# A change to a kernel

A Trainium2 kernel in Tile. Each change is traced through the code before it is run; then its result is given, and at the end why.

## The inputs

From the reference program:

~~~python
D_MODEL = 1024
BATCH = 1
SEQ = 256
DEPTH = 1
HEAD_DIM = 64
SCALE = HEAD_DIM ** -0.5
EPS = 1e-6
NEG = -1e30
DIL_PAIRS = ((128, 1), (512, 4), (2048, 16))
N_DIL_GROUPS = len(DIL_PAIRS)
HEADS_A = 8
WIDTH_A = N_DIL_GROUPS * HEADS_A * HEAD_DIM
OUT_A = HEADS_A * HEAD_DIM
ROT_DIM_A = HEAD_DIM // 4
THETA_PARTIAL = 500000.0
HEADS_B_Q = 8
HEADS_B_KV = 2
WIDTH_B_Q = HEADS_B_Q * HEAD_DIM
WIDTH_B_KV = HEADS_B_KV * HEAD_DIM
OUT_B = WIDTH_B_Q
Q_BLOCK = 128
GRID_W = 64
THETA_AXIAL = 10000.0
N_BRANCHES = 2
IN_COLS = 3 * WIDTH_A + WIDTH_B_Q + 2 * WIDTH_B_KV + N_BRANCHES * D_MODEL
N_EXPERTS = 32
TOP_K = 4
D_FF = 1024
SWIGLU_LIMIT = 7.0
SWIGLU_ALPHA = 1.702
EXPERT_BLOCK = 128
DEPTH_2 = 2
N_MIXERS = 3
GDN_DK = 128
GDN_DV = 128
GDN_HEADS = D_MODEL // GDN_DK
GDN_CONV = 4
GDN_CHUNK = 64
GDN_QK = GDN_HEADS * GDN_DK
GDN_V = GDN_HEADS * GDN_DV
GDN_IN = 2 * GDN_QK + 2 * GDN_V + 2 * GDN_HEADS
MOBA_DH = 128
MOBA_HEADS = D_MODEL // MOBA_DH
MOBA_BLOCK = 256
def setup_inputs(seed=0):
    out = dict(first_inputs(seed))
    for name, value in second_inputs(seed + 1).items():
        if name != "x":
            out[name + "_2"] = value
    return out
def setup_inputs(seed=0):
    import zlib
    import numpy as np
    out = dict(_drawn_inputs(seed))
    spreads = {}
    factors = {'qn_a': 3.053,
     'kn_a': 5.092,
     'qn_b': 3.459,
     'b_gate_up': 4.705,
     'b_down': 5.343,
     'a_norm_g_2': 22.807}
    for name, (base, spread) in spreads.items():
        noise = np.random.default_rng([zlib.crc32(name.encode()), seed]).standard_normal(out[name].shape)
        drawn = base * np.exp(spread * noise) if base else spread * noise
        out[name] = jnp.asarray(drawn.astype(out[name].dtype))
    for name, factor in factors.items():
        out[name] = (out[name] * factor).astype(out[name].dtype)
    return out
~~~

## The kernel

This version passes the check below. Parts that the changes do not touch are left out, as marked.

~~~python
import math
from contextlib import ExitStack
import numpy as np
import concourse.bass as bass
import concourse.tile as tile
from concourse import mybir
from concourse.bass import ds
from concourse._compat import with_exitstack
F32 = mybir.dt.float32
F32R = mybir.dt.float32r
I32 = mybir.dt.int32
U32 = mybir.dt.uint32
AF = mybir.ActivationFunctionType
OP = mybir.AluOpType
AX = mybir.AxisListType
D = 1024
S = 256
NE = 32
NEG = -1e30
RING = 8
ALPHA = (2 * 2) ** 0.25
def bcast(ap, n):
    return bass.AP(tensor=ap.tensor, offset=ap.offset, ap=[[0, n]] + [list(x) for x in ap.ap])
class Ring:
    def __init__(self, nc, pool, plan, depth):
        self.nc, self.pool, self.plan, self.depth = nc, pool, plan, depth
        self.tiles, self.at, self.freed = [], 0, 0
    def _load(self):
        i = len(self.tiles)
        if i >= len(self.plan):
            return
        shape, parts = self.plan[i]
        t = self.pool.tile([128, 2048], F32, name="ring")
        n = int(np.prod(shape))
        v = t[:, :n]
        if len(shape) == 2:
            v = v.rearrange("p (a b) -> p a b", a=shape[0])
        elif len(shape) == 3:
            v = v.rearrange("p (a b c) -> p a b c", a=shape[0], b=shape[1])
        for dst, src in parts:
            self.nc.sync.dma_start(dst(v), src)
        self.tiles.append(v)
    def prime(self):
        while len(self.tiles) < min(self.depth, len(self.plan)):
            self._load()
    def get(self):
        v = self.tiles[self.at]
        self.tiles[self.at] = None if False else v
        self.at += 1
        return v
    def free(self):
        self.freed += 1
        self._load()
@with_exitstack
def kernel_body(ctx: ExitStack, tc: tile.TileContext, a, out, dbg=None):
# ... lines 56 to 58 left out
    P = nc.NUM_PARTITIONS
    cst = ctx.enter_context(tc.tile_pool(name="cst", bufs=1))
    ringp = ctx.enter_context(tc.tile_pool(name="ringp", bufs=RING))
    split = ctx.enter_context(tc.tile_pool(name="split", bufs=3))
    psum = ctx.enter_context(tc.tile_pool(name="psum", bufs=2, space=bass.MemoryType.PSUM))
    plan = []
    same = lambda v: v
    def cols(w, k0, nk, c0, n):
        return w[k0 * 128:(k0 + nk) * 128, c0:c0 + n].rearrange("(k p) c -> p k c", p=128)
    w_in = a["w_in"]
    def plan_cols(w, c0, n=512, nk=8, per=4):
        for k in range(0, nk, per):
            plan.append(((per, n), [(same, cols(w, k, per, c0, n))]))
    plan_cols(w_in, 4608)
    plan_cols(w_in, 5120, 256, 8, 8)
    for hp in range(4):
        for g in range(3):
            for k in range(0, 8, 4):
                plan.append(((4, 384), [(same, cols(w_in, k, 4, (hp * 3 + g) * 384, 384))]))
    plan_cols(w_in, 5376)
    plan_cols(w_in, 5376 + 512)
# ... lines 80 to 96 left out
    ZG = ((Z0 + 672, 368), (Z0, 336), (Z0 + 336, 336))
# ... lines 98 to 105 left out
    def plan_ffn(i):
        w13, w2 = a["f_w13"][i], a["f_w2"][i]
        for j in range(11):
            plan_cols(w13, j * 256, 256, 8, 8)
            plan_cols(w13, 2816 + j * 256, 256, 8, 8)
        plan_cols(w2, 0, 1024, 22, 2)
# ... lines 112 to 118 left out
    ring = Ring(nc, ringp, plan, RING)
    def const(name, shape, src, eng=nc.scalar):
        t = cst.tile(shape, F32, name=name)
        eng.dma_start(t, src)
        return t
    b1 = ctx.enter_context(ExitStack())
    res = b1.enter_context(tc.tile_pool(name="res1", bufs=1))
    wk = b1.enter_context(tc.tile_pool(name="wk1", bufs=2))
    xp = wk.tile([128, 2, D], F32, name="big8", bufs=1)
# ... lines 128 to 131 left out
    maskA = res.tile([128, 2, 512], F32)
    nc.scalar.dma_start(maskA, a["c_mask_a"].rearrange("(t p) k -> p t k", p=128))
    rope_a = res.tile([128, 2, 3, 16], F32)
    nc.scalar.dma_start(rope_a[:, :, 0:2, :], a["c_rope_a"].rearrange("(t p) (c d) -> p t c d", p=128, c=2))
    rope_b = res.tile([128, 2, 2, 64], F32)
    nc.scalar.dma_start(rope_b, a["c_rope_b"].rearrange("(t p) (c d) -> p t c d", p=128, c=2))
    gqk_a = res.tile([128, 2, 3, 64], F32)
    nc.scalar.dma_start(gqk_a[:, 0], bcast(a["qn_a"], 128))
    nc.scalar.dma_start(gqk_a[:, 1], bcast(a["kn_a"], 128))
    gqk_b = res.tile([128, 2, 64], F32)
# ... lines 142 to 145 left out
    ones = cst.tile([128, 128], F32)
# ... lines 147 to 151 left out
    mhalf = cst.tile([128, 32], F32)
    nc.gpsimd.memset(mhalf, -0.5)
    def rsqrt(dst, src, scale, eps):
        n = dst.shape[-1]
        nc.gpsimd.tensor_scalar(dst, src, scale, eps, op0=OP.mult, op1=OP.add)
        nc.gpsimd.tensor_tensor(dst, dst, mhalf[:, :n], op=OP.pow)
    def f32(ap):
        return ap.bitcast(F32)
    class Halves:
        def __init__(self, n_tiles, unit, ahead=2):
            self.left, self.unit, self.ahead = n_tiles, unit, ahead
            self.q, self.cur, self.pos = [], None, 0
        def _emit(self):
# ... lines 165 to 172 left out
            wh = split.tile([128, 1024], F32R, name="wh")
            wl = split.tile([128, 1024], F32R, name="wl")
# ... lines 175 to 187 left out
        def get(self):
            while len(self.q) <= self.ahead and self._emit():
                pass
            return self.q.pop(0)
    def dense_tok(ps, xh, xl, hv, nk, n, unit, k0=0, first=True, last=True):
        for k in range(nk):
            if k % unit == 0:
                wh, wl = hv.get()
            for t in range(2):
                hs = xh[:, k0 + k, t * 128:(t + 1) * 128]
                ls = xl[:, k0 + k, t * 128:(t + 1) * 128]
                u = k % unit
                o = ps[:, t, :n]
                nc.tensor.matmul(o, hs, wh[:, u], start=first and k == 0, stop=False)
                nc.tensor.matmul(o, hs, wl[:, u], start=False, stop=False)
                nc.tensor.matmul(o, ls, wh[:, u], start=False, stop=last and k == nk - 1)
    def transposed(dst_fn, src, nd, evac):
        for k in range(0, nd, 2):
            pt = psum.tile([128, 2, 256], F32, name="tp")
            for kk in range(2):
                for t in range(2):
                    nc.tensor.transpose(pt[:, kk, t * 128:(t + 1) * 128],
                                        src[:, t, (k + kk) * 128:(k + kk + 1) * 128], ident)
            evac(k, pt)
    ss = wk.tile([128, 24], F32, name="ss")
    sq = wk.tile([128, 2, 512], F32, name="sq", bufs=1)
    hT_h = res.tile([128, 8, S], F32R)
    hT_l = res.tile([128, 8, S], F32R)
    rs = wk.tile([128, 24], F32, name="rs")
# ... lines 217 to 222 left out
    def evac_h(k, pt):
        for kk in range(2):
            nc.scalar.activation(hT_h[:, k + kk], pt[:, kk], AF.Copy, scale=g_mix[:, k + kk:k + kk + 1])
            nc.vector.scalar_tensor_tensor(hT_l[:, k + kk], pt[:, kk], g_mix[:, k + kk:k + kk + 1],
                                           f32(hT_h[:, k + kk]), op0=OP.mult, op1=OP.subtract)
    transposed(None, hx, 8, evac_h)
    def qk_a(ps, which, dstT):
        q = wk.tile([128, 2, 6, 64], F32, name="qn")
        gain = gqk_a[:, which, :, None, :].to_broadcast([128, 3, 2, 64])
        n = 384
        sqt = wk.tile([128, 2, 512], F32, name="sq", bufs=1)
        nc.scalar.activation(sqt[:, :, :n], ps[:, :, :n], AF.Square)
        s_ = wk.tile([128, 24], F32, name="ss")
        r_ = wk.tile([128, 24], F32, name="rs")
# ... lines 237 to 245 left out
        tmp = wk.tile([128, 2, 6, 16], F32, name="rtmp")
# ... lines 247 to 252 left out
        for g0, ng in ((0, 2), (2, 1)):
            pt = psum.tile([128, 2, 256], F32, name="tp")
# ... lines 255 to 259 left out
    def qk_b(ps, which, dstT, nh):
        q = wk.tile([128, 2, 8, 64], F32, name="tmp4")[:, :, :nh]
        n, nb = nh * 64, nh // 2
        sqt = wk.tile([128, 2, 512], F32, name="sq", bufs=1)
        nc.scalar.activation(sqt[:, :, :n], ps[:, :, :n], AF.Square)
        s_ = wk.tile([128, 24], F32, name="ss")
        r_ = wk.tile([128, 24], F32, name="rs")
# ... lines 267 to 275 left out
        tmp = wk.tile([128, 2, 8, 64], F32, name="tmp4")[:, :, :nh]
# ... lines 277 to 285 left out
        for b0 in range(0, nb, 2):
            pt = psum.tile([128, 2, 256], F32, name="tp")
# ... lines 288 to 293 left out
    oA_h = res.tile([128, 4, S], F32R)
    oA_l = res.tile([128, 4, S], F32R)
    oB_h = res.tile([128, 4, S], F32R)
    oB_l = res.tile([128, 4, S], F32R)
    QA, KA, VA = {}, {}, {}
    def att_a(hp):
        q, k, v = QA[hp], KA[hp], VA[hp]
        Pm, PT = {}, {}
        def scores(h, t):
            sc = psum.tile([128, 512], F32, name="sc")
# ... lines 304 to 309 left out
            pm = wk.tile([128, 512], F32, name="pm", bufs=4)
            mx = wk.tile([128, 4], F32, name="mx", bufs=4)
# ... lines 312 to 318 left out
        def flip(h):
            pt = wk.tile([128, 8, 128], F32, name="pt")
            for half in range(2):
                tp = psum.tile([128, 4, 128], F32, name="tp")
# ... lines 323 to 331 left out
        def pv(h, o):
            pt = PT[h]
            oo = o[64 * h:64 * h + 64]
            vs = lambda g, t: v[:, t, g, 64 * h:64 * h + 64]
            pq = pt.rearrange("p (b t) k -> p b (t k)", t=2)
            nc.tensor.matmul(oo, vs(0, 0), pq[:, 0], start=True, stop=False, skip_group_check=True)
            nc.tensor.matmul(oo, vs(0, 1), pq[:, 1], start=False, stop=False, skip_group_check=True)
            for g in (1, 2):
                for t in range(2):
                    nc.tensor.matmul(oo[:, t * 128:(t + 1) * 128], vs(g, t), pt[:, 2 + 2 * g + t],
                                     start=False, stop=(g == 2), skip_group_check=True)
# ... lines 343 to 348 left out
        o = psum.tile([128, 256], F32, name="sc")
# ... lines 350 to 353 left out
    def att_b(b):
        Pm, PT = {}, {}
        def scores(x):
            sc = psum.tile([128, 2, 256], F32, name="sc")
# ... lines 358 to 360 left out
            pm = wk.tile([128, 2, 256], F32, name="pm", bufs=4)
            mx = wk.tile([128, 8], F32, name="mxb", bufs=4)
# ... lines 363 to 371 left out
        def flip(x):
            tp = psum.tile([128, 2, 256], F32, name="tp")
            for kt in range(2):
                for t in range(2):
                    nc.tensor.transpose(tp[:, kt, t * 128:(t + 1) * 128], Pm[x][:, t, kt * 128:(kt + 1) * 128], ident)
            pt = wk.tile([128, 8, 128], F32, name="pt")[:, :4].rearrange("p (a b) c -> p a (b c)", a=2)
            nc.vector.tensor_copy(pt, tp)
            PT[x] = pt
# ... lines 380 to 383 left out
        o = psum.tile([128, 256], F32, name="sc")
# ... lines 385 to 390 left out
    qB = res.tile([128, 4, S], F32)
    kB = res.tile([128, 1, S], F32)
    vB = res.tile([128, 2, 128], F32)
    ps = psum.tile([128, 2, 512], F32, name="mm")
    dense_tok(ps, hT_h, hT_l, Halves(2, 2), 8, 512, 2)
    qk_b(ps, 0, qB, 8)
    ps = psum.tile([128, 2, 512], F32, name="mm")
# ... lines 398 to 401 left out
    for hp in range(4):
        QA[hp] = wk.tile([128, 3, S], F32, name="qa")
        KA[hp] = wk.tile([128, 3, S], F32, name="ka")
        VA[hp] = wk.tile([128, 2, 3, 128], F32, name="va")
        for g in range(3):
            ps = psum.tile([128, 2, 512], F32, name="mm")
# ... lines 408 to 414 left out
    gb = wk.tile([128, 2, D], F32, name="big8", bufs=1)
    nc.gpsimd.dma_start(gb.rearrange("p a b -> p (a b)"), bcast(a["b_gate"], 128))
    acc = cst.tile([128, 2, D], F32)
    merged = acc
    sig = {}
    def gates(br):
        hv = Halves(4, 2)
        for c in range(2):
            ps = psum.tile([128, 2, 512], F32, name="mm")
            dense_tok(ps, hT_h, hT_l, hv, 8, 512, 2)
            sig[c] = wk.tile([128, 2, 512], F32, name="tmp4")
            nc.vector.tensor_tensor(sig[c], ps, gb[:, br, None, c * 512:(c + 1) * 512].to_broadcast([128, 2, 512]),
                                    op=OP.add)
            nc.scalar.activation(sig[c], sig[c], AF.Sigmoid)
    def branch(br, oh, ol):
        hv = Halves(2, 2)
        for c in range(2):
            ps = psum.tile([128, 2, 512], F32, name="mm")
            dense_tok(ps, oh, ol, hv, 4, 512, 2)
            m = merged[:, :, c * 512:(c + 1) * 512]
            if br == 0:
                nc.vector.tensor_tensor(m, ps, sig[c], op=OP.mult)
            else:
                nc.vector.tensor_tensor(sig[c], ps, sig[c], op=OP.mult)
                nc.vector.tensor_tensor(m, m, sig[c], op=OP.add)
# ... lines 440 to 444 left out
    def evac_m(k, pt):
        for kk in range(2):
            nat = pt[:, kk].rearrange("p (r j i) -> p i j r", r=4, j=4)
            v = lambda t: t[:, k + kk].rearrange("p (i j r) -> p i j r", j=4, r=4)
            nc.scalar.activation(v(mT_h), nat, AF.Copy)
            nc.vector.tensor_tensor(v(mT_l), nat, v(f32(mT_h)), op=OP.subtract)
    transposed(None, merged, 8, evac_m)
    xn = wk.tile([128, 2, D], F32, name="big8", bufs=1)
    nc.scalar.dma_start(xn, a["x"].rearrange("(t p) d -> p t d", p=128))
    hv = Halves(4, 2)
    for c in range(2):
        ps = psum.tile([128, 2, 512], F32, name="mm")
# ... lines 457 to 464 left out
    mres = b2.enter_context(tc.tile_pool(name="mres", bufs=1))
    mp = b2.enter_context(tc.tile_pool(name="mp", bufs=2))
    g_ffn_row = mres.tile([128, D], F32)
    nc.gpsimd.dma_start(g_ffn_row, bcast(a["norm_ffn_row"], 128))
    bgu = mres.tile([128, NE * 16], F32)
    nc.gpsimd.dma_start(bgu, a["b_gate_up"])
    b_down = mres.tile([NE, D], F32)
    nc.gpsimd.dma_start(b_down, a["b_down"])
    x1T = mp.tile([128, 8, S], F32, name="big8", bufs=1)
    def evac_x1(k, pt):
        nc.scalar.activation(x1T[:, k:k + 2], pt, AF.Copy)
    transposed(None, acc, 8, evac_x1)
    lp = psum.tile([128, 2, NE], F32, name="sc")
# ... lines 478 to 480 left out
    ssm = mres.tile([128, 2], F32)
    rsm = mres.tile([128, 2], F32)
    sqm = mp.tile([128, 2, 512], F32, name="ysb")
# ... lines 484 to 486 left out
    lg = mres.tile([128, 2, NE], F32)
    mx8 = mres.tile([128, 2, 8], F32)
    ix8 = mres.tile([128, 2, 8], U32)
    ixf = mres.tile([128, 2, 8], F32)
# ... lines 491 to 495 left out
    oh = mres.tile([128, 2, 4, NE], F32)
# ... lines 497 to 499 left out
    sel = mres.tile([128, 2, NE], F32)
    nc.vector.tensor_reduce(sel, oh.rearrange("p t j e -> p t e j"), axis=AX.X, op=OP.add)
    rkp = psum.tile([128, 3, NE], F32, name="sc")
# ... lines 503 to 507 left out
    rk = mres.tile([128, 2, NE], F32)
    nc.vector.scalar_tensor_tensor(rk, rkp[:, :2], 1.0, sel, op0=OP.add, op1=OP.mult)
    nc.vector.tensor_scalar(rk, rk, -1.0, None, op0=OP.add)
    cmax = mres.tile([128, 1], F32)
    cmaxi = mres.tile([128, 1], I32)
    nc.vector.tensor_reduce(cmax, rkp[:, 2], axis=AX.X, op=OP.max)
    nc.vector.tensor_copy(cmaxi, cmax)
    g4 = mres.tile([128, 2, 4], F32)
    gsum = mres.tile([128, 4], F32)
# ... lines 517 to 521 left out
    gm = mres.tile([128, 2, NE], F32)
# ... lines 523 to 525 left out
    h2 = mp.tile([128, 2, D], F32, name="big8", bufs=1)
    h2_h = mres.tile([128, 2, D], F32R)
    h2_l = mres.tile([128, 2, D], F32R)
# ... lines 529 to 532 left out
    gmT = mres.tile([NE, S], F32)
    tp = psum.tile([128, 2, 128], F32, name="tp")
# ... lines 535 to 537 left out
    for t in range(2):
        for n in range(2):
            o = psum.tile([128, 512], F32, name="tp")
# ... lines 541 to 543 left out
    def gather(rks, n, xe):
        ps = mp.tile([128, 2, n, 64], F32R, name="psel%d" % n)
# ... lines 546 to 549 left out
        for k in range(0, 8, 2):
            tp = psum.tile([128, 2, 256], F32, name="tp")
# ... lines 552 to 558 left out
    def gate_up(x, wt, bias):
        ps = psum.tile([128, 2, 512], F32, name="mm")
# ... lines 561 to 567 left out
        gu = mp.tile([128, 2, 512], F32, name="gu")
        act = mp.tile([128, 8, 64], F32, name="act", bufs=3)
        for n in range(2):
            nc.scalar.activation(gu[:, n], ps[:, n], AF.Copy)
            tp = psum.tile([128, 4, 128], F32, name="tp")
            for j in range(4):
                nc.tensor.transpose(tp[:, j], gu[:, n, j * 128:(j + 1) * 128], ident)
            g = mp.tile([128, 4, 64], F32, name="g")
            u = mp.tile([128, 4, 64], F32, name="u")
            sg = mp.tile([128, 4, 64], F32, name="sg")
# ... lines 578 to 586 left out
    def combine(y, rks, gms, rows):
        g = mp.tile([128, 2, 128], F32, name="gsel")
# ... lines 589 to 592 left out
        tp = psum.tile([128, 2, 128], F32, name="tp")
        for t in range(2):
            nc.tensor.transpose(tp[:rows, t], g[:, t, :rows], ident)
        gT = mp.tile([128, 2, 128], F32, name="gT")
        nc.vector.tensor_copy(gT[:rows], tp[:rows])
        for t in range(2):
            for n in range(2):
                o = psum.tile([128, 512], F32, name="sc")
# ... lines 601 to 604 left out
    with tc.If(most > 64):
        with tc.For_i(0, NE, 1) as e:
            rke = mp.tile([128, 2, 1], F32, name="rke", bufs=1)
            gme = mp.tile([128, 2, 1], F32, name="gme", bufs=1)
            be = mp.tile([128, 16], F32, name="be", bufs=1)
# ... lines 610 to 612 left out
            for w in range(1, 4):
                rkw = mp.tile([128, 2, 1], F32, name="rkw")
                nc.vector.tensor_scalar(rkw, rke, -64.0 * w, None, op0=OP.add)
                xe = mp.tile([128, 8, 64], F32, name="xe1", bufs=1)
                gather(lambda t: rkw[:, t], 1, xe)
                def wt(k):
                    if k is None:
                        return None
                    w_ = mp.tile([128, 2048], F32, name="big8", bufs=1)
                    nc.sync.dma_start(w_, a["w_gate_up"][ds(e, 1), k * 128:(k + 1) * 128, :]
                                      .rearrange("a p f -> p (a f)"))
                    return w_
                act = gate_up(lambda k: xe[:, k], wt, be)
                ps = psum.tile([128, 2, 512], F32, name="mm")
                for k in range(8):
                    w_ = mp.tile([128, 2048], F32, name="big8", bufs=1)
# ... lines 629 to 633 left out
                y = mp.tile([128, 2, 512], F32, name="ysb")
                nc.scalar.activation(y[:64], ps[:64], AF.Copy)
                combine(y, lambda t, h: rkw[:, t], lambda t, h: gme[:, t], 64)
    def free_ring(k):
        if k is None:
            ring.free()
            return None
        return ring.get()
    for e in range(0, NE, 2):
        if e % 4 == 0:
            xe = mp.tile([128, 8, 256], F32, name="xe")
# ... lines 645 to 649 left out
        ps = psum.tile([128, 2, 512], F32, name="mm")
# ... lines 651 to 660 left out
        y = mp.tile([128, 2, 512], F32, name="ysb")
# ... lines 662 to 667 left out
    r2 = ctx.enter_context(tc.tile_pool(name="r2", bufs=1))
    xT_h = r2.tile([128, 8, S], F32R)
    xT_l = r2.tile([128, 8, S], F32R)
    res_t = acc
    lncol = r2.tile([128, 4, 2, 8], F32)
    nc.gpsimd.dma_start(lncol, a["c_ln_cols"].rearrange("p (l c k) -> p l c k", l=4, c=2))
    def evac_plain(k, pt):
        nc.scalar.activation(xT_h[:, k:k + 2], pt, AF.Copy)
        nc.vector.tensor_tensor(xT_l[:, k:k + 2], pt, f32(xT_h[:, k:k + 2]), op=OP.subtract)
    transposed(None, res_t, 8, evac_plain)
    def dense_feat(ps, hv, nf, unit, k):
        wh, wl = hv.get()
        for u in range(unit):
            for f in range(nf):
                c = slice(f * 128, (f + 1) * 128)
                o = ps[:, f]
                first = k + u == 0 and f % 2 == 0
                nc.tensor.matmul(o, wh[:, u, c], xT_h[:, k + u], start=first, stop=False, skip_group_check=True)
                nc.tensor.matmul(o, wl[:, u, c], xT_h[:, k + u], start=False, stop=False, skip_group_check=True)
                nc.tensor.matmul(o, wh[:, u, c], xT_l[:, k + u], start=False, stop=k + u == 7, skip_group_check=True)
    def layer_norm(ln, pool, want_T=True):
        x = res_t
        gb = pool.tile([128, 2048], F32, name="lnrow", bufs=1)
        nc.gpsimd.dma_start(gb, bcast(a["c_ln_rows"][ln], 128))
        gb = gb.rearrange("p (a b) -> p a b", a=2)
        st = pool.tile([128, 2, 2, 6], F32, name="bnst")
        mv = pool.tile([128, 2, 2], F32, name="bnmv")
        rstd = pool.tile([128, 2], F32, name="lnrs")
# ... lines 696 to 702 left out
        if want_T:
            def evac(k, pt):
                for kk in range(2):
                    gc_, bc_ = lncol[:, ln, 0, k + kk:k + kk + 1], lncol[:, ln, 1, k + kk:k + kk + 1]
                    full = pool.tile([128, S], F32, name="lnfull")
                    nc.scalar.activation(xT_h[:, k + kk], pt[:, kk], AF.Identity, scale=gc_, bias=bc_)
                    nc.vector.tensor_scalar(full, pt[:, kk], gc_, bc_, op0=OP.mult, op1=OP.add)
                    nc.vector.tensor_tensor(xT_l[:, k + kk], full, f32(xT_h[:, k + kk]), op=OP.subtract)
# ... lines 711 to 714 left out
    def out_proj(oh, ol):
        hv = Halves(4, 2)
        for c in range(2):
            ps = psum.tile([128, 2, 512], F32, name="mm")
            dense_tok(ps, oh, ol, hv, 8, 512, 2)
            s_ = slice(c * 512, (c + 1) * 512)
            nc.vector.scalar_tensor_tensor(res_t[:, :, s_], res_t[:, :, s_], ALPHA, ps, op0=OP.mult, op1=OP.add)
    def ffn(i, ln, last):
        with tc.tile_pool(name="ff1_%d" % i, bufs=1) as fr, tc.tile_pool(name="ff2_%d" % i, bufs=2) as fw:
            aT_h = fr.tile([128, 22, S], F32R)
            aT_l = fr.tile([128, 22, S], F32R)
            hv = Halves(22, 4)
            for j in range(11):
                ps = psum.tile([128, 2, 2, 256], F32, name="mm")
# ... lines 729 to 731 left out
                s_ = fw.tile([128, 2, 256], F32, name="silu")
# ... lines 733 to 737 left out
            pss = [psum.tile([128, 2, 512], F32, name="mm") for _ in range(2)]
# ... lines 739 to 753 left out
    def gdn():
        with tc.tile_pool(name="gd1", bufs=1) as gr, tc.tile_pool(name="gd2", bufs=2) as gw:
            conv = gr.tile([128, 8, 3, 4], F32)
            nc.gpsimd.dma_start(conv, a["a_conv"].rearrange("p (h f j) -> p h f j", h=8, f=3))
            dtb = gr.tile([128, 8], F32)
            nc.gpsimd.dma_start(dtb, bcast(a["a_dt_bias"], 128))
            alog = gr.tile([128, 8], F32)
            nc.gpsimd.dma_start(alog, bcast(a["a_a_log"], 128))
            ng = gr.tile([128, 1], F32)
            nc.gpsimd.dma_start(ng, a["a_norm_g"])
            cmask = gr.tile([128, 128], F32)
            nc.gpsimd.dma_start(cmask, a["c_causal"])
            upper = gr.tile([128, 128], F32)
            nc.gpsimd.dma_start(upper, a["c_upper"])
            lev = gr.tile([128, 7, 128], F32)
            nc.gpsimd.dma_start(lev, a["c_levels"].rearrange("p (l c) -> p l c", l=7))
            O = gr.tile([128, 2, D], F32)
            ba = gr.tile([128, 2, 16], F32)
            def zproj(groups, ba=None):
                hv = Halves(2 * len(groups), 2)
                for i, (c0, n) in enumerate(groups):
                    ps = psum.tile([128, 2, 512], F32, name="mm")
                    dense_tok(ps, xT_h, xT_l, hv, 8, n, 2)
                    nz = min(n, Z0 + D - c0)
                    if ba is not None:
                        nc.vector.tensor_copy(ba, ps[:, :, nz:n])
                    z = gr.tile([128, 2, 352], F32, name="z%d" % (0 if ba is not None else 1))[:, :, :nz]
                    nc.scalar.activation(z, ps[:, :, :nz], AF.Silu)
                    yield c0 - Z0, z
            z0 = next(zproj(ZG[:1], ba))
            sm = lambda nm: gr.tile([128, 2, 8], F32, name=nm)
            beta, x_, ax, e_, u_, d_, i0, g_ = [sm("gs%d" % i) for i in range(8)]
            bl, al = ba[:, :, 0:8], ba[:, :, 8:16]
            V = nc.vector
# ... lines 788 to 805 left out
            gp = psum.tile([128, 3, 8], F32, name="sc")
# ... lines 807 to 809 left out
            gc_ = gr.tile([128, 3, 8], F32)
            V.tensor_copy(gc_, gp)
            eg1 = gr.tile([128, 8], F32)
            kd0 = gr.tile([128, 8], F32)
# ... lines 814 to 816 left out
            dT = gr.tile([128, 8, 2, 128], F32)
            egR = gr.tile([128, 8, 128], F32)
            for t in range(2):
                for h0 in (0, 4):
                    rp = psum.tile([128, 4, 128], F32, name="sc")
                    for h in range(4):
                        nc.tensor.matmul(rp[:, h], g_[:, t, h0 + h:h0 + h + 1].to_broadcast([128, 128]), upper,
                                         start=True, stop=True)
                    for h in range(4):
# ... lines 826 to 831 left out
            cs = [slice(0, 128), slice(128, 256)]
            T4 = [(hh, t) for hh in range(2) for t in range(2)]
            def project(p):
                qkv = gw.tile([128, 2048], F32, name="big")[:, :1536].rearrange("p (a b c) -> p a b c", a=2, b=3)
                for hh in range(2):
                    h = 2 * p + hh
                    ps = psum.tile([128, 4, 256], F32, name="mm")
                    for k in range(0, 8, 2):
                        dense_feat(ps, hv, 3, 2, k)
                    for f in range(3):
                        w_ = lambda j: conv[:, h, f, j:j + 1]
                        nc.scalar.activation(qkv[:, hh, f], ps[:, f], AF.Copy, scale=w_(3))
                        for sft in range(1, 4):
                            V.scalar_tensor_tensor(qkv[:, hh, f, sft:], ps[:, f, :S - sft], w_(3 - sft),
                                                   qkv[:, hh, f, sft:], op0=OP.mult, op1=OP.add)
                    nc.scalar.activation(qkv[:, hh], qkv[:, hh], AF.Silu)
                return qkv
            def chunks(p, qkv):
                hs = slice(2 * p, 2 * p + 2)
                ssq = gw.tile([128, 2, 2, 2], F32, name="ssq")
                rr = gw.tile([128, 2, 2, 2], F32, name="rr")
                flat = lambda x: x.rearrange("p a b c -> p (a b c)")
                tpq = []
                for hh in range(2):
                    tq = psum.tile([128, 2, 2, 128], F32, name="tp")
                    tpq.append(tq)
                    for i in range(2):
                        for t in range(2):
                            nc.tensor.transpose(tq[:, i, t], qkv[:, hh, i, cs[t]], ident)
                    for i in range(2):
                        for t in range(2):
                            sq_ = gw.tile([128, 128], F32, name="gsq")
                            nc.scalar.activation(sq_, tq[:, i, t], AF.Square, accum_out=ssq[:, hh, i, t:t + 1])
                    rsqrt(rr[:, hh].rearrange("p a b -> p (a b)"), ssq[:, hh].rearrange("p a b -> p (a b)"), 1.0, 1e-6)
                rq, rk_ = rr[:, :, 0], rr[:, :, 1]
                cb = gw.tile([128, 2, 2], F32, name="cb")
                ck = gw.tile([128, 2, 2], F32, name="ck")
                cq = gw.tile([128, 2, 2, 2], F32, name="cq")
                V.tensor_tensor(cb, rk_, beta[:, :, hs].rearrange("p t h -> p h t"), op=OP.mult)
                V.tensor_tensor(ck[:, :, 0], rk_[:, :, 0], kd0[:, hs], op=OP.mult)
                V.scalar_tensor_tensor(ck[:, :, 1], cb[:, :, 1], -1.0, eg1[:, hs], op0=OP.mult, op1=OP.mult)
                V.tensor_scalar(cq[:, 0], rq, 128.0 ** -0.5, None, op0=OP.mult)
                V.tensor_tensor(cq[:, 1], cq[:, 0], cq[:, 0], op=OP.mult)
                kf = gw.tile([128, 2, 2, 128], F32, name="kf")
                vb = gw.tile([128, 2, 2, 128], F32, name="vb")
                for hh, t in T4:
                    nc.scalar.activation(kf[:, hh, t], tpq[hh][:, 1, t], AF.Copy, scale=ck[:, hh, t:t + 1])
                tpv = psum.tile([128, 2, 2, 128], F32, name="tp")
                for hh, t in T4:
                    nc.tensor.transpose(tpv[:, hh, t], qkv[:, hh, 2, cs[t]], ident)
                V.tensor_tensor(vb, tpv, beta[:, :, hs].rearrange("p t h -> p h t")[:, :, :, None]
                                .to_broadcast([128, 2, 2, 128]), op=OP.mult)
                rp = psum.tile([128, 2, 2, 128], F32, name="sc")
                for hh, t in T4:
                    nc.tensor.matmul(rp[:, hh, t], cb[:, hh, t:t + 1].to_broadcast([128, 128]), ident,
                                     start=True, stop=True)
                dTp = dT[:, hs]
                t1 = gw.tile([128, 2, 2, 128], F32, name="BT")
                V.tensor_tensor(t1, rp, dTp, op=OP.mult)
                LT = gw.tile([128, 2, 2, 128], F32, name="LT")
                AT = gw.tile([128, 2, 2, 128], F32, name="AT")
                for i, dst in ((1, LT), (0, AT)):
                    kk_ = psum.tile([128, 2, 2, 128], F32, name="sc")
                    for hh, t in T4:
                        nc.tensor.matmul(kk_[:, hh, t], qkv[:, hh, 1, cs[t]], qkv[:, hh, i, cs[t]],
                                         start=True, stop=True)
                    for hh, t in T4:
                        V.scalar_tensor_tensor(dst[:, hh, t], kk_[:, hh, t], rr[:, hh, 1, t:t + 1],
                                               (t1 if i else dTp)[:, hh, t], op0=OP.mult, op1=OP.mult)
                W = gw.tile([128, 4, 128], F32, name="W")
                L4 = LT.rearrange("p a b c -> p (a b) c")
                lv = lambda l: lev[:, l, None, :].to_broadcast([128, 4, 128])
                V.tensor_tensor(W, L4, lv(0), op=OP.mult)
                V.tensor_tensor(W, ident[:, None, :].to_broadcast([128, 4, 128]), W, op=OP.subtract)
                for l in range(1, 7):
                    tx = psum.tile([128, 4, 128], F32, name="tp")
                    for i in range(4):
                        nc.tensor.transpose(tx[:, i], W[:, i], ident)
                    X = gw.tile([128, 4, 128], F32, name="X")
                    nc.scalar.activation(X, tx, AF.Copy)
                    pb = psum.tile([128, 4, 128], F32, name="sc")
                    for i in range(4):
                        nc.tensor.matmul(pb[:, i], L4[:, i], X[:, i], start=True, stop=True)
                    BT = gw.tile([128, 4, 128], F32, name="BT")
                    V.tensor_tensor(BT, pb, lv(l), op=OP.mult)
                    pz = psum.tile([128, 4, 128], F32, name="sc")
                    for i in range(4):
                        nc.tensor.matmul(pz[:, i], BT[:, i], W[:, i], start=True, stop=True)
                    V.tensor_tensor(W, W, pz, op=OP.subtract)
                qd = gw.tile([128, 2, 128], F32, name="qd")
                V.tensor_tensor(qd, qkv[:, :, 0, 128:], egR[:, hs], op=OP.mult)
                pw = psum.tile([128, 4, 128], F32, name="sc")
                uw = gw.tile([128, 4, 128], F32, name="X")
                for hh in range(2):
                    nc.tensor.matmul(pw[:, hh], W[:, 2 * hh], vb[:, hh, 0], start=True, stop=True)
                for hh in range(2):
                    nc.tensor.matmul(pw[:, 2 + hh], kf[:, hh, 1], W[:, 2 * hh + 1], start=True, stop=True)
                nc.scalar.activation(uw, pw, AF.Copy)
                p1 = psum.tile([128, 4, 128], F32, name="sc")
                sv = gw.tile([128, 4, 128], F32, name="BT")
                for hh in range(2):
                    nc.tensor.matmul(p1[:, hh], kf[:, hh, 0], uw[:, hh], start=True, stop=True)
                V.tensor_copy(sv[:, :2], p1[:, :2])
                for hh in range(2):
                    nc.tensor.matmul(p1[:, 2 + hh], W[:, 2 * hh + 1], vb[:, hh, 1], start=True, stop=False)
                    nc.tensor.matmul(p1[:, 2 + hh], uw[:, 2 + hh], sv[:, hh], start=False, stop=True)
                V.tensor_copy(sv[:, 2:], p1[:, 2:])
                po = psum.tile([128, 2, 2, 128], F32, name="sc")
                for hh in range(2):
                    nc.tensor.matmul(po[:, hh, 0], AT[:, hh, 0], uw[:, hh], start=True, stop=True)
                    nc.tensor.matmul(po[:, hh, 1], qd[:, hh], sv[:, hh], start=True, stop=False)
                    nc.tensor.matmul(po[:, hh, 1], AT[:, hh, 1], sv[:, 2 + hh], start=False, stop=True)
                sso = gw.tile([128, 2, 2], F32, name="sso")
                ro = gw.tile([128, 2, 2], F32, name="ro")
                for hh, t in T4:
                    sq_ = gw.tile([128, 128], F32, name="gsq")
                    nc.scalar.activation(sq_, po[:, hh, t], AF.Square, accum_out=sso[:, hh, t:t + 1])
                V.tensor_tensor(sso, sso, cq[:, 1], op=OP.mult)
                rsqrt(ro.rearrange("p a b -> p (a b)"), sso.rearrange("p a b -> p (a b)"), 1.0 / 128, 1e-6)
                V.tensor_tensor(ro, ro, cq[:, 0], op=OP.mult)
                for hh, t in T4:
                    h = 2 * p + hh
                    nc.scalar.activation(O[:, t, h * 128:(h + 1) * 128], po[:, hh, t], AF.Copy,
                                         scale=ro[:, hh, t:t + 1])
            for p in range(4):
                chunks(p, project(p))
            zg = zproj(ZG[1:])
            for c0, z in (z0, next(zg), next(zg)):
                c = slice(c0, c0 + z.shape[2])
                V.tensor_tensor(O[:, :, c], O[:, :, c], z, op=OP.mult)
            oT_h = gw.tile([128, 8, S], F32R, name="big")
            oT_l = gw.tile([128, 8, S], F32R, name="big")
            for h in range(8):
                to = psum.tile([128, 2, 128], F32, name="tp")
                for t in range(2):
                    nc.tensor.transpose(to[:, t], O[:, t, h * 128:(h + 1) * 128], ident)
                tof = to.rearrange("p a b -> p (a b)")
                nc.scalar.activation(oT_h[:, h], tof, AF.Copy, scale=ng)
                V.scalar_tensor_tensor(oT_l[:, h], tof, ng, f32(oT_h[:, h]), op0=OP.mult, op1=OP.subtract)
            out_proj(oT_h, oT_l)
            layer_norm(0, gw)
    def moba():
        with tc.tile_pool(name="mo1", bufs=1) as gr, tc.tile_pool(name="mo2", bufs=2) as gw:
            rope = gr.tile([128, 2, 2, 32], F32)
            nc.gpsimd.dma_start(rope, a["c_rope_m"].rearrange("(t p) (c d) -> p t c d", p=128, c=2))
            cmask = gr.tile([128, 256], F32)
            nc.gpsimd.memset(cmask[:, :128], 0.0)
            nc.gpsimd.dma_start(cmask[:, 128:], a["c_causal_q"])
            oT_h = gr.tile([128, 8, S], F32R)
            oT_l = gr.tile([128, 8, S], F32R)
            sc_ = 128.0 ** -0.5
            V = nc.vector
            hv = Halves(12, 2)
            for half in range(2):
                T = {}
                for i in range(2):
                    ps = psum.tile([128, 2, 512], F32, name="mm")
                    dense_tok(ps, xT_h, xT_l, hv, 8, 512, 2)
                    q = gw.tile([128, 2, 4, 128], F32, name="q")
                    nc.scalar.activation(q.rearrange("p t h d -> p t (h d)"), ps, AF.Copy)
                    tmp = gw.tile([128, 2, 4, 32], F32, name="rt")
                    rb = lambda c, lo, hi: rope[:, :, c, None, lo:hi].to_broadcast([128, 2, 4, hi - lo])
                    V.tensor_tensor(tmp[..., :16], q[..., 16:32], rb(1, 0, 16), op=OP.mult)
                    V.tensor_tensor(tmp[..., 16:], q[..., :16], rb(1, 16, 32), op=OP.mult)
                    V.tensor_tensor(q[..., :32], q[..., :32], rb(0, 0, 32), op=OP.mult)
                    V.tensor_tensor(q[..., :32], q[..., :32], tmp, op=OP.add)
                    T[i] = gw.tile([128, 4, S], F32, name="qT%d" % i)
                    for h in range(0, 4, 2):
                        tp = psum.tile([128, 2, 256], F32, name="tp")
# ... lines 1001 to 1004 left out
                ps = psum.tile([128, 2, 512], F32, name="mm")
                dense_tok(ps, xT_h, xT_l, hv, 8, 512, 2)
                v = gw.tile([128, 2, 4, 128], F32, name="v")
                nc.scalar.activation(v.rearrange("p t h d -> p t (h d)"), ps, AF.Copy)
                for h in range(4):
                    sp = psum.tile([128, 2, 256], F32, name="sc")
                    pm = gw.tile([128, 2, 256], F32, name="pm", bufs=3)
                    mx = gw.tile([128, 8], F32, name="mx", bufs=3)
# ... lines 1013 to 1027 left out
                    tp = psum.tile([128, 3, 128], F32, name="tp")
# ... lines 1029 to 1031 left out
                    pt = gw.tile([128, 3, 128], F32, name="pt", bufs=3)
                    V.tensor_copy(pt, tp)
                    o = psum.tile([128, 256], F32, name="sc")
# ... lines 1035 to 1048 left out
def host_layouts(inputs):
    f = np.float32
    A = {k: np.asarray(v) for k, v in inputs.items()}
# ... lines 1052 to 1086 left out
    def angles(pos, half, theta):
        inv = f(theta) ** (-(np.arange(half, dtype=f) / f(half)))
        ang = pos.astype(f)[:, None] * inv[None, :].astype(f)
        return np.cos(ang).astype(f), np.sin(ang).astype(f)
# ... lines 1091 to 1120 left out
_OUT = (S, D)
def kernel(**inputs):
# ... lines 1123 to 1127 left out
    for name, arr in host_layouts(inputs).items():
        arrays[f"in_{name}_dram"] = arr
        aps[name] = nc.dram_tensor(f"in_{name}_dram", arr.shape, mybir.dt.from_np(arr.dtype),
                                   kind="ExternalInput").ap()
    out = nc.dram_tensor("out_0_dram", _OUT, F32, kind="ExternalOutput").ap()
# ... lines 1133 to 1137 left out
~~~

## The check

Each version is built for the chip and then run in the instruction-level simulator with its race detector on. The run must end, and the outputs must be finite and agree with the reference within bounds. A version can fail by a data race, a semaphore race, a deadlock, NaN or inf, wrong values, a read of memory that it has not written, or a refusal by the build. The simulator fills memory that was never written with NaN and refuses most reads of bytes that still belong to an earlier tile. Tile gives a tile its slot at its first write; tiles of one tag take their slots in the order in which the code first writes them, while other ready work may be reordered; a deadlock over slots is found when the kernel is built.

## Change 1, to the kernel above

~~~diff
--- before.py
+++ after.py
@@ -51,6 +51,10 @@
     def free(self):
         self.freed += 1
         self._load()
+def lockstep(*gens):
+    gens = list(gens)
+    while gens:
+        gens = [g for g in gens if next(g, 0) is None]
 @with_exitstack
 def kernel_body(ctx: ExitStack, tc: tile.TileContext, a, out, dbg=None):
     nc = tc.nc
@@ -848,13 +852,13 @@
                 return qkv
             def chunks(p, qkv):
                 hs = slice(2 * p, 2 * p + 2)
-                ssq = gw.tile([128, 2, 2, 2], F32, name="ssq")
-                rr = gw.tile([128, 2, 2, 2], F32, name="rr")
+                ssq = gw.tile([128, 2, 2, 2], F32, name="ssq%d" % (p % 2), bufs=1)
+                rr = gw.tile([128, 2, 2, 2], F32, name="rr%d" % (p % 2), bufs=1)
                 flat = lambda x: x.rearrange("p a b c -> p (a b c)")
-                tpq = []
+                kf = gw.tile([128, 2, 2, 128], F32, name="kf%d" % (p % 2), bufs=1)
                 for hh in range(2):
+                    yield
                     tq = psum.tile([128, 2, 2, 128], F32, name="tp")
-                    tpq.append(tq)
                     for i in range(2):
                         for t in range(2):
                             nc.tensor.transpose(tq[:, i, t], qkv[:, hh, i, cs[t]], ident)
@@ -862,35 +866,37 @@
                         for t in range(2):
                             sq_ = gw.tile([128, 128], F32, name="gsq")
                             nc.scalar.activation(sq_, tq[:, i, t], AF.Square, accum_out=ssq[:, hh, i, t:t + 1])
-                    rsqrt(rr[:, hh].rearrange("p a b -> p (a b)"), ssq[:, hh].rearrange("p a b -> p (a b)"), 1.0, 1e-6)
+                    nc.scalar.activation(kf[:, hh], tq[:, 1], AF.Copy)
+                rsqrt(flat(rr), flat(ssq), 1.0, 1e-6)
                 rq, rk_ = rr[:, :, 0], rr[:, :, 1]
-                cb = gw.tile([128, 2, 2], F32, name="cb")
-                ck = gw.tile([128, 2, 2], F32, name="ck")
-                cq = gw.tile([128, 2, 2, 2], F32, name="cq")
+                cb = gw.tile([128, 2, 2], F32, name="cb%d" % (p % 2), bufs=1)
+                ck = gw.tile([128, 2, 2], F32, name="ck%d" % (p % 2), bufs=1)
+                cq = gw.tile([128, 2, 2, 2], F32, name="cq%d" % (p % 2), bufs=1)
                 V.tensor_tensor(cb, rk_, beta[:, :, hs].rearrange("p t h -> p h t"), op=OP.mult)
                 V.tensor_tensor(ck[:, :, 0], rk_[:, :, 0], kd0[:, hs], op=OP.mult)
                 V.scalar_tensor_tensor(ck[:, :, 1], cb[:, :, 1], -1.0, eg1[:, hs], op0=OP.mult, op1=OP.mult)
                 V.tensor_scalar(cq[:, 0], rq, 128.0 ** -0.5, None, op0=OP.mult)
                 V.tensor_tensor(cq[:, 1], cq[:, 0], cq[:, 0], op=OP.mult)
-                kf = gw.tile([128, 2, 2, 128], F32, name="kf")
-                vb = gw.tile([128, 2, 2, 128], F32, name="vb")
-                for hh, t in T4:
-                    nc.scalar.activation(kf[:, hh, t], tpq[hh][:, 1, t], AF.Copy, scale=ck[:, hh, t:t + 1])
+                vb = gw.tile([128, 2, 2, 128], F32, name="vb%d" % (p % 2), bufs=1)
+                V.tensor_tensor(kf, kf, ck[:, :, :, None].to_broadcast([128, 2, 2, 128]), op=OP.mult)
+                yield
                 tpv = psum.tile([128, 2, 2, 128], F32, name="tp")
                 for hh, t in T4:
                     nc.tensor.transpose(tpv[:, hh, t], qkv[:, hh, 2, cs[t]], ident)
                 V.tensor_tensor(vb, tpv, beta[:, :, hs].rearrange("p t h -> p h t")[:, :, :, None]
                                 .to_broadcast([128, 2, 2, 128]), op=OP.mult)
+                yield
                 rp = psum.tile([128, 2, 2, 128], F32, name="sc")
                 for hh, t in T4:
                     nc.tensor.matmul(rp[:, hh, t], cb[:, hh, t:t + 1].to_broadcast([128, 128]), ident,
                                      start=True, stop=True)
                 dTp = dT[:, hs]
-                t1 = gw.tile([128, 2, 2, 128], F32, name="BT")
+                t1 = gw.tile([128, 2, 2, 128], F32, name="BT%d" % (p % 2), bufs=1)
                 V.tensor_tensor(t1, rp, dTp, op=OP.mult)
-                LT = gw.tile([128, 2, 2, 128], F32, name="LT")
-                AT = gw.tile([128, 2, 2, 128], F32, name="AT")
+                LT = gw.tile([128, 2, 2, 128], F32, name="LT%d" % (p % 2), bufs=1)
+                AT = gw.tile([128, 2, 2, 128], F32, name="AT%d" % (p % 2), bufs=1)
                 for i, dst in ((1, LT), (0, AT)):
+                    yield
                     kk_ = psum.tile([128, 2, 2, 128], F32, name="sc")
                     for hh, t in T4:
                         nc.tensor.matmul(kk_[:, hh, t], qkv[:, hh, 1, cs[t]], qkv[:, hh, i, cs[t]],
@@ -898,37 +904,42 @@
                     for hh, t in T4:
                         V.scalar_tensor_tensor(dst[:, hh, t], kk_[:, hh, t], rr[:, hh, 1, t:t + 1],
                                                (t1 if i else dTp)[:, hh, t], op0=OP.mult, op1=OP.mult)
-                W = gw.tile([128, 4, 128], F32, name="W")
+                W = gw.tile([128, 4, 128], F32, name="W%d" % (p % 2), bufs=1)
                 L4 = LT.rearrange("p a b c -> p (a b) c")
                 lv = lambda l: lev[:, l, None, :].to_broadcast([128, 4, 128])
                 V.tensor_tensor(W, L4, lv(0), op=OP.mult)
                 V.tensor_tensor(W, ident[:, None, :].to_broadcast([128, 4, 128]), W, op=OP.subtract)
                 for l in range(1, 7):
+                    yield
                     tx = psum.tile([128, 4, 128], F32, name="tp")
                     for i in range(4):
                         nc.tensor.transpose(tx[:, i], W[:, i], ident)
-                    X = gw.tile([128, 4, 128], F32, name="X")
+                    X = gw.tile([128, 4, 128], F32, name="X%d" % (p % 2), bufs=1)
                     nc.scalar.activation(X, tx, AF.Copy)
+                    yield
                     pb = psum.tile([128, 4, 128], F32, name="sc")
                     for i in range(4):
                         nc.tensor.matmul(pb[:, i], L4[:, i], X[:, i], start=True, stop=True)
-                    BT = gw.tile([128, 4, 128], F32, name="BT")
+                    BT = gw.tile([128, 4, 128], F32, name="BT%d" % (p % 2), bufs=1)
                     V.tensor_tensor(BT, pb, lv(l), op=OP.mult)
+                    yield
                     pz = psum.tile([128, 4, 128], F32, name="sc")
                     for i in range(4):
                         nc.tensor.matmul(pz[:, i], BT[:, i], W[:, i], start=True, stop=True)
                     V.tensor_tensor(W, W, pz, op=OP.subtract)
-                qd = gw.tile([128, 2, 128], F32, name="qd")
+                qd = gw.tile([128, 2, 128], F32, name="qd%d" % (p % 2), bufs=1)
                 V.tensor_tensor(qd, qkv[:, :, 0, 128:], egR[:, hs], op=OP.mult)
+                yield
                 pw = psum.tile([128, 4, 128], F32, name="sc")
-                uw = gw.tile([128, 4, 128], F32, name="X")
+                uw = gw.tile([128, 4, 128], F32, name="X%d" % (p % 2), bufs=1)
                 for hh in range(2):
                     nc.tensor.matmul(pw[:, hh], W[:, 2 * hh], vb[:, hh, 0], start=True, stop=True)
                 for hh in range(2):
                     nc.tensor.matmul(pw[:, 2 + hh], kf[:, hh, 1], W[:, 2 * hh + 1], start=True, stop=True)
                 nc.scalar.activation(uw, pw, AF.Copy)
+                yield
                 p1 = psum.tile([128, 4, 128], F32, name="sc")
-                sv = gw.tile([128, 4, 128], F32, name="BT")
+                sv = gw.tile([128, 4, 128], F32, name="BT%d" % (p % 2), bufs=1)
                 for hh in range(2):
                     nc.tensor.matmul(p1[:, hh], kf[:, hh, 0], uw[:, hh], start=True, stop=True)
                 V.tensor_copy(sv[:, :2], p1[:, :2])
@@ -936,13 +947,14 @@
                     nc.tensor.matmul(p1[:, 2 + hh], W[:, 2 * hh + 1], vb[:, hh, 1], start=True, stop=False)
                     nc.tensor.matmul(p1[:, 2 + hh], uw[:, 2 + hh], sv[:, hh], start=False, stop=True)
                 V.tensor_copy(sv[:, 2:], p1[:, 2:])
+                yield
                 po = psum.tile([128, 2, 2, 128], F32, name="sc")
                 for hh in range(2):
                     nc.tensor.matmul(po[:, hh, 0], AT[:, hh, 0], uw[:, hh], start=True, stop=True)
                     nc.tensor.matmul(po[:, hh, 1], qd[:, hh], sv[:, hh], start=True, stop=False)
                     nc.tensor.matmul(po[:, hh, 1], AT[:, hh, 1], sv[:, 2 + hh], start=False, stop=True)
-                sso = gw.tile([128, 2, 2], F32, name="sso")
-                ro = gw.tile([128, 2, 2], F32, name="ro")
+                sso = gw.tile([128, 2, 2], F32, name="sso%d" % (p % 2), bufs=1)
+                ro = gw.tile([128, 2, 2], F32, name="ro%d" % (p % 2), bufs=1)
                 for hh, t in T4:
                     sq_ = gw.tile([128, 128], F32, name="gsq")
                     nc.scalar.activation(sq_, po[:, hh, t], AF.Square, accum_out=sso[:, hh, t:t + 1])
@@ -953,8 +965,10 @@
                     h = 2 * p + hh
                     nc.scalar.activation(O[:, t, h * 128:(h + 1) * 128], po[:, hh, t], AF.Copy,
                                          scale=ro[:, hh, t:t + 1])
-            for p in range(4):
-                chunks(p, project(p))
+            pj = [project(0), project(1)]
+            lockstep(chunks(0, pj[0]), chunks(1, pj[1]))
+            pj = [project(2), project(3)]
+            lockstep(chunks(2, pj[0]), chunks(3, pj[1]))
             zg = zproj(ZG[1:])
             for c0, z in (z0, next(zg), next(zg)):
                 c = slice(c0, c0 + z.shape[2])
~~~

### Trace

1. The diff, hunk by hunk.
- New `lockstep(*gens)`: steps each generator once per round and keeps those for which `next(g, 0) is None`.
- `chunks` head: `ssq`, `rr`, `kf` get names with `p % 2` and `bufs=1`. `tpq` is gone. A `yield` comes before each `tq` (tag "tp").
- After the squares: `nc.scalar.activation(kf[:, hh], tq[:, 1], AF.Copy)`, and a single `rsqrt` over all 8 columns. `cb`, `ck`, `cq`, `vb` are renamed, and `kf` is scaled in place on VectorE.
- Middle: yields before `tpv`, `rp`, each `kk_`, `tx`, `pb`, `pz`. `BT`, `LT`, `AT`, `W`, `X` get parity names.
- Tail: yields before `pw`, `p1`, `po`. `qd`, `uw` (tag X), `sv` (tag BT), `sso`, `ro` get parity names.
- Driver: two projections, then a lockstep over two chunks, twice.

2. Does `lockstep` run every generator to its end? A bare `yield` gives None, so `g` stays. At exhaustion `next(g, 0)` gives 0, `0 is None` is False, and `g` is dropped after its last section has been emitted. Yields per generator: 2 (hh) + 1 (`tpv`) + 1 (`rp`) + 2 (`kk_`) + 6·3 + 3 = 27. Both generators therefore take 28 calls and end in the same round. Section 28 holds `po` and the writes of `O`. All code is emitted.

3. Do names captured across a yield get mixed? `hs`, `flat`, `lv`, `L4`, `t1`, `W`, `dst` are locals of each generator frame, and `p` is its argument. `T4`, `cs`, `dT`, `egR`, `lev`, `beta`, `kd0`, `eg1` are only read. The two frames share no writable name except `O`, where columns `h*128` are 0 to 255 for p=0 and 256 to 511 for p=1. They are disjoint.

4. Driver and "big" slots. `qkv` uses tag "big" with 2 buffers in `gw`. `project(0)` takes one and `project(1)` the other; both stay live through `qd`, which reads `qkv[:, :, 0, 128:]` in the section after l=6. `project(2)` needs the slot of `project(0)`, and every reader of that tile is emitted by the first lockstep. The same holds for `project(3)`. `oT_h` and `oT_l` come after the second lockstep. At no point does a third "big" tile need writing while its release lies later in code order. There is no cycle.

5. Does the weight order still match the plan? `project` calls `dense_feat(ps, hv, 3, 2, k)`, four gets per head, heads 0,1,2,3 then 4..7. `chunks` takes nothing from `hv`, so the get sequence is that of the old loop. `_emit` is partly left out, but it is called only from `get`, whose order has not moved. The ring DMAs, `wh`/`wl` in "split" (3 buffers) and "mm" keep their relative order.

6. PSUM slots. "tp" and "sc" have 2 buffers of one bank each. Could two interleaved chunks hold banks across a yield and starve each other? Sections one by one: `tq` is written by 4 transposes, then read by 4 squares and the `kf` copy, before the next yield. `tpv` is read by `vb`; `rp` by `t1`; each `kk_` by its four `scalar_tensor_tensor`; `tx` by `X`; `pb` by `BT`; `pz` by `W`; `pw` by `uw`; `p1` by both `sv` copies; `po` by the squares and the final activations. Each PSUM tile is finished within the section that opens it. The old `tpq` held both "tp" banks until `ck` was ready, and that would have been awkward across yields; it was removed. First writes then run c0, c1, c0, c1, each waiting only on tiles whose readers were emitted earlier.

7. Single-buffer SBUF tags. First trip, p=0: `BT0` is first `t1`, read by the `kk_` loop at i=1 only. Then `BT` at l=1 is written after those reads in code order. At l=3, `BT0` is rewritten by the `pb` product after `pz` of l=2 has read the old one. Last: `sv` takes `BT0` after `pz` of l=6. Is any older BT tile read after that? `po` reads `sv`, not an old BT. `X0`: X at l=6 is read by `pb`, then `uw` is written by `activation(uw, pw)`, and `uw` is read by `p1` and `po`. Old X is not read again. `LT0` is read through `L4` up to l=6, and its next tile is p=2's. `kf0` is read by `pw` and `p1`, `AT0` by `po`, `cq0` by the last `ro` product; p=2 writes all of them afterwards. Tile waits for those reads. It costs overlap, not correctness.

8. Does p=1 touch a p=0 tag? 0 % 2 and 1 % 2 differ, as do 2 % 2 and 3 % 2. The only shared one is "gsq" with 2 buffers, which is written and never read, so its rotation cannot strand a reader.

9. The new `kf` path. `tq` is [128, i, t, 128]; `tq[:, 1]` is [128, 2, 128], the transposed k for both t, and `kf[:, hh]` is [128, 2, 128]. Both hh trips run before the in-place multiply, so all four blocks are written. `ck[:, :, :, None].to_broadcast([128, 2, 2, 128])` indexes [hh, t], the factor that the old `scale=ck[:, hh, t:t + 1]` applied. Is `ck` complete by then? Columns `[:, :, 0]` and `[:, :, 1]` are both written above. The fp32 product is the same value. Operands are all SBUF at partition 0, so neither the cross-quadrant hazard nor the Trainium skill's VectorE limit of one PSUM input applies. In-place output overlaps input exactly, element on element.

10. The merged `rsqrt`. `flat(rr)` is [128, 8], so `mhalf[:, :8]` fits in 32 columns. `ssq` columns: 2·2·2 = 8, each filled by an `accum_out` over hh, i, t before the call. Same arithmetic, SBUF only, legal on GpSimd. Both GpSimd instructions cover the same partitions per core, and Tile adds the wait anyway.

11. Accumulation flags in `p1`: `start=True` on `p1[:, 2]` clears the bank's bits but not the data, and `p1[:, :2]` is already complete. The group hh=0 closes with `uw`·`sv` before hh=1 opens. The other chunk's `p1` is another tile in another bank, so its `start` cannot clear these bits. In `po`, each pair likewise closes before the next start.

12. Space. Every renamed tag went from one name × 2 buffers to two names × 1 buffer of the same shape: for X 2·2048 B before, 2·2048 B after. `kf`, `vb`, `W`, `qd` and the small ones likewise. The growth is zero. PSUM tags are unchanged: 2·4 KiB + 2·2 KiB + 2·2 KiB = 16 KiB.

13. Weighing. No fault was found. The riskiest new access is the reuse of single-buffered `BT0`/`X0` by `sv` and `uw` under interleaving; it closes because the last `pz` and `pb` reads precede them in each generator and parity separates the pair. The PSUM rotation closes on every tile being consumed before its next `yield`. The forecast is a pass.

Verdict before the run: it passes the check (chance of passing: 95 in 100).

### Result

The version passed the check.

## Why change 1 passed

A near version deadlocked:

~~~text
DeadlockException: Deadlock detected!
Tile tp_8109 (needed by I-8110, InstMatmult from kernel.py::865) is waiting for a slot of tag 'tp' (without tag= or offset=, a tile's tag is its name) of pool 'psum' (bufs=2); all of that tag's slots are held by tp_8079, tp_8094.
Tile big_8567 (needed by I-8661, InstActivation from kernel.py::847) is waiting for a slot of tag 'big' (without tag= or offset=, a tile's tag is its name) of pool 'gd2' (bufs=2); all of that tag's slots are held by big_7639, big_7862.
[cut]
~~~

From that version to this one:

~~~diff
--- before.py
+++ after.py
@@ -856,9 +856,8 @@
                 rr = gw.tile([128, 2, 2, 2], F32, name="rr%d" % (p % 2), bufs=1)
                 flat = lambda x: x.rearrange("p a b c -> p (a b c)")
-                tpq = []
+                kf = gw.tile([128, 2, 2, 128], F32, name="kf%d" % (p % 2), bufs=1)
                 for hh in range(2):
                     yield
                     tq = psum.tile([128, 2, 2, 128], F32, name="tp")
-                    tpq.append(tq)
                     for i in range(2):
                         for t in range(2):
@@ -868,5 +867,6 @@
                             sq_ = gw.tile([128, 128], F32, name="gsq")
                             nc.scalar.activation(sq_, tq[:, i, t], AF.Square, accum_out=ssq[:, hh, i, t:t + 1])
-                    rsqrt(rr[:, hh].rearrange("p a b -> p (a b)"), ssq[:, hh].rearrange("p a b -> p (a b)"), 1.0, 1e-6)
+                    nc.scalar.activation(kf[:, hh], tq[:, 1], AF.Copy)
+                rsqrt(flat(rr), flat(ssq), 1.0, 1e-6)
                 rq, rk_ = rr[:, :, 0], rr[:, :, 1]
                 cb = gw.tile([128, 2, 2], F32, name="cb%d" % (p % 2), bufs=1)
@@ -878,8 +878,6 @@
                 V.tensor_scalar(cq[:, 0], rq, 128.0 ** -0.5, None, op0=OP.mult)
                 V.tensor_tensor(cq[:, 1], cq[:, 0], cq[:, 0], op=OP.mult)
-                kf = gw.tile([128, 2, 2, 128], F32, name="kf%d" % (p % 2), bufs=1)
                 vb = gw.tile([128, 2, 2, 128], F32, name="vb%d" % (p % 2), bufs=1)
-                for hh, t in T4:
-                    nc.scalar.activation(kf[:, hh, t], tpq[hh][:, 1, t], AF.Copy, scale=ck[:, hh, t:t + 1])
+                V.tensor_tensor(kf, kf, ck[:, :, :, None].to_broadcast([128, 2, 2, 128]), op=OP.mult)
                 yield
                 tpv = psum.tile([128, 2, 2, 128], F32, name="tp")
~~~

The weak point is the two-buffer PSUM tag `tp`, now shared by two interleaved chunks. In the passing version each `tq` has its last reader, `nc.scalar.activation(kf[:, hh], tq[:, 1], AF.Copy)`, before the next `yield`. The factor is applied later in SBUF by `V.tensor_tensor(kf, kf, ck...)`, so no `tp` tile outlives its section.

The near version kept `tpq.append(tq)` and, after the squares, read both tiles again in `tpq[hh][:, 1, t]` with `scale=ck[...]`, for the hh=0 tile past a later `yield`. Chunk 0 and chunk 1 each write their hh=0 `tq`, which fills both slots. Chunk 0's hh=1 `tq` then needs a slot. Freeing its hh=0 tile needs `ck`, then `rr` and `ssq` for hh=1, and so that same unwritten tile. Chunk 1 stands the same way.

This fits `tp_8109` waiting on `tp_8079, tp_8094`; which chunk owns each is likely, since the message does not say. The `big_8567` wait is likely a consequence: the third `qkv` cannot start while both earlier ones have readers blocked. The original non-interleaved loop kept `tpq` safely, because one chunk's two tiles fit two slots.

The deciding rule is slot release after the last access, with first writes of a tag in code order; it comes from the checker's stated rule and the message.

On a chip. No chip run of this version is shown, and a pass in the simulator leaves that open.

The trace in hindsight. The forecast was right. Step 6 decided it: each PSUM tile is consumed before the next `yield`, and it names `tpq` as the old holder of both `tp` banks.

Step 8 is false in "The only shared one is "gsq"": `tp`, `sc` and the `big` tag of `qkv` are shared by both parities too. Steps 4 and 6 cover them.

Step 4 is false in "in the section after l=6": no `yield` separates the last `pz` from `qd`, so `qd` is in section 25 of 28, the one with that `pz`. Its conclusion stands.

Step 5 leans on the left-out `_emit`. The pass settles its weight order and the slot doubts of steps 4, 6 and 7 for the checker.

To carry over. When chunks that share a two-buffer PSUM tag are interleaved with yields, check that each tile's last reader comes before the next yield, and does not depend on a later tile of that tag.
